# A change to a kernel

A Trainium2 kernel in Tile. Each change is traced through the code before it is run; then its result is given, and at the end why.

## The inputs

From the reference program:

~~~python
D_MODEL = 1024
BATCH = 1
SEQ = 512
DEPTH = 2
N_HEADS = 16
HEAD_DIM = D_MODEL // N_HEADS
HD = N_HEADS * HEAD_DIM
D_FF = ((8 * D_MODEL + 3 * 256 - 1) // (3 * 256)) * 256
PLE_DIM = 256
BLOCK_Q = 128
N_A = DEPTH // 2
N_B = DEPTH - N_A
EPS = 1e-6
kernel_name = 'yoco_stickbreak_fox_hybrid'
_drawn_inputs = setup_inputs
def setup_inputs(seed: int = 0) -> dict:
    key = jax.random.key(seed)
    ks = jax.random.split(key, 20)
    f32 = jnp.float32
    def w(k, shape, fan_in, extra=1.0):
        return jax.random.normal(k, shape, f32) * (fan_in ** -0.5) * extra
    def gain(k, shape):
        return 1.0 + 0.05 * jax.random.normal(k, shape, f32)
    res_scale = (2.0 * DEPTH) ** -0.5
    return {
        'x': jax.random.normal(ks[0], (BATCH, SEQ, D_MODEL), f32),
        'p': jax.random.normal(ks[1], (DEPTH, BATCH, SEQ, PLE_DIM), f32),
        'attn_norm_g': gain(ks[2], (DEPTH, D_MODEL)),
        'sb_w_qkv': w(ks[3], (N_A, D_MODEL, 3 * HD), D_MODEL),
        'sb_w_o': w(ks[4], (N_A, HD, D_MODEL), HD, res_scale),
        'shared_norm_g': gain(ks[5], (D_MODEL,)),
        'shared_w_kvf': w(ks[6], (D_MODEL, 2 * HD + N_HEADS), D_MODEL),
        'shared_b_f': 0.1 * jax.random.normal(ks[7], (N_HEADS,), f32),
        'shared_k_norm_g': gain(ks[8], (HEAD_DIM,)),
        'fox_w_q': w(ks[9], (N_B, D_MODEL, HD), D_MODEL),
        'fox_q_norm_g': gain(ks[10], (N_B, HEAD_DIM)),
        'fox_w_o': w(ks[11], (N_B, HD, D_MODEL), HD, res_scale),
        'ffn_norm_g': gain(ks[12], (DEPTH, D_MODEL)),
        'ffn_w_gu': w(ks[13], (DEPTH, D_MODEL, 2 * D_FF), D_MODEL),
        'ffn_w_d': w(ks[14], (DEPTH, D_FF, D_MODEL), D_FF, res_scale),
        'ple_norm_g': gain(ks[15], (DEPTH, D_MODEL)),
        'ple_w_gate': w(ks[16], (DEPTH, D_MODEL, D_MODEL), D_MODEL),
        'ple_w_proj': w(ks[17], (DEPTH, PLE_DIM, D_MODEL), PLE_DIM, res_scale),
    }
def setup_inputs(seed=0):
    import zlib
    import numpy as np
    out = dict(_drawn_inputs(seed))
    spreads = {}
    factors = {'attn_norm_g': 2.671,
     'shared_norm_g': 3.205,
     'shared_b_f': 5.806,
     'shared_k_norm_g': 8.0,
     'fox_q_norm_g': 6.839,
     'ple_norm_g': 8.0}
    for name, (base, spread) in spreads.items():
        noise = np.random.default_rng([zlib.crc32(name.encode()), seed]).standard_normal(out[name].shape)
        drawn = base * np.exp(spread * noise) if base else spread * noise
        out[name] = __import__('jax').numpy.asarray(drawn.astype(out[name].dtype))
    for name, factor in factors.items():
        out[name] = (out[name] * factor).astype(out[name].dtype)
    return out
~~~

## The kernel

This version passes the check below.

~~~python
from contextlib import ExitStack, nullcontext
import numpy as np
import concourse.bass as bass
import concourse.tile as tile
from concourse import mybir
from concourse.masks import make_identity
from concourse._compat import with_exitstack
F32 = mybir.dt.float32
F32R = mybir.dt.float32r
AF = mybir.ActivationFunctionType
ALU = mybir.AluOpType
PSUM = bass.MemoryType.PSUM
P = 128
S = 512
ND = 8
NF = 22
NH = 16
NP = 8
EPS = 1e-6
EXPLN = "natural_log_exp_and_others"
LASTS = [(0, 384), (384, 128)]
FULL = [(0, 512)]
G_ATTN = (0, 32)
G_FFN = (8, 40)
G_PLE = (16, 48)
G_SHARED = 24
C_KG, C_QG, C_BF = 56, 57, 58
NG = 60
WO_SPLIT = 4
I32 = mybir.dt.int32
BF16 = mybir.dt.bfloat16
def run(steps):
    while True:
        try:
            next(steps)
        except StopIteration as e:
            return e.value
class Filler:
    def __init__(self):
        self.queue = []
    def add(self, name, steps):
        self.queue.append((name, steps))
    def pump(self, n):
        while n > 0 and self.queue:
            try:
                next(self.queue[0][1])
                n -= 1
            except StopIteration:
                self.queue.pop(0)
                n -= 1
    def finish(self, name):
        while any(q[0] == name for q in self.queue):
            self.pump(1)
    def drain(self):
        while self.queue:
            self.pump(1)
@with_exitstack
def trunk(ctx, tc, xT, pT, small, wf, wall, out, dump=None):
    nc = tc.nc
    dump = dump or {}
    const = ctx.enter_context(tc.tile_pool(name="const", bufs=1))
    res = ctx.enter_context(tc.tile_pool(name="res", bufs=1))
    wpool = ctx.enter_context(tc.tile_pool(name="wpool", bufs=3))
    tp = ctx.enter_context(tc.tile_pool(name="tp", bufs=4))
    ppool = {}
    dpool = ctx.enter_context(tc.tile_pool(name="dpool", bufs=1, space=bass.MemoryType.DRAM))
    sm = const.tile([P, NG], F32, name="sm")
    nc.sync.dma_start(sm, small)
    h = []
    for k in range(ND):
        h.append(res.tile([P, S], F32, name=f"h{k}", tag=f"h{k}"))
    ident = const.tile([P, P], F32, name="ident")
    make_identity(nc, ident)
    identb = const.tile([P, P], BF16, name="identb")
    nc.vector.tensor_copy(identb, ident)
    masks = []
    for i, (op, fill) in enumerate(((ALU.is_gt, -1.0e30), (ALU.is_ge, 1.0e30))):
        mf = tp.tile([P, S], F32, name="mf", tag="ta")
        nc.gpsimd.memset(mf[:, :P], 0.0)
        nc.gpsimd.affine_select(out=mf[:, :P], in_=mf[:, :P], pattern=[[1, P]], compare_op=op,
                                fill=fill, base=0, channel_multiplier=-1)
        mb = const.tile([P, P], BF16, name=f"mask{i}")
        nc.vector.tensor_copy(mb, mf[:, :P])
        masks.append(mb)
    one = const.tile([P, 1], F32, name="one")
    nc.vector.memset(one, 1.0)
    gq8 = const.tile([P, 1], F32, name="gq8")
    nc.vector.tensor_scalar_mul(gq8, sm[:, C_QG:C_QG + 1], -0.125)
    def table(name):
        tc.keep_in_program_order(nc.scalar.preload_act_table_set(name))
    def minus(out, a, b):
        nc.vector.tensor_tensor(out, a, b.bitcast(F32), ALU.subtract)
    raws, units = {}, {}
    gains = {}
    state = {"unit": 0, "block": 0, "low": "vector"}
    NU = wall.shape[0]
    def fetch(u):
        raws[u] = wpool.tile([P, 1024], F32, name=f"raw{u}", tag="raw", bufs=2)
        nc.sync.dma_start(raws[u], wall[u])
    def load_unit(u):
        if u not in raws:
            fetch(u)
        raw = raws.pop(u)
        wh = wpool.tile([P, 1024], F32R, name=f"wh{u}", tag="wh", bufs=WBUFS)
        wl = wpool.tile([P, 1024], F32R, name=f"wl{u}", tag="wl", bufs=WBUFS)
        if u in gains:
            c0, nk = gains[u]
            n = 1024 // nk
            for k in range(nk):
                c, g = slice(k * n, (k + 1) * n), sm[:, c0 + k:c0 + k + 1]
                nc.scalar.activation(wh[:, c], raw[:, c], AF.Copy, scale=g)
                nc.vector.scalar_tensor_tensor(wl[:, c], raw[:, c], g, wh[:, c].bitcast(F32),
                                               ALU.mult, ALU.subtract)
        else:
            nc.scalar.copy(wh, raw)
            if state["low"] == "dma":
                nc.scalar.activation(wl, raw, AF.Copy, scale=-1.0)
                nc.gpsimd.dma_start(wl, wall[u], accum_op=ALU.add)
            else:
                minus(wl, raw, wh)
        units[u] = (wh, wl)
    def block(b, nb=1):
        u = b // 8
        while state["unit"] <= min(u + AHEAD, NU - 1):
            load_unit(state["unit"])
            state["unit"] += 1
        wh, wl = units[u]
        c = (b % 8) * P
        return wh[:, c:c + nb * P], wl[:, c:c + nb * P]
    def take(n):
        b = state["block"]
        state["block"] = b + n
        return b
    bh = [res.tile([P, ND, S], F32R, name=f"bh{i}", tag=f"bh{i}") for i in range(2)]
    bl = [res.tile([P, ND, S], F32R, name=f"bl{i}", tag=f"bl{i}") for i in range(2)]
    acc = res.tile([P, S], F32, name="acc")
    def emit_x(k, buf, gcol, square=True, c0=0, cn=S):
        c = slice(c0, c0 + cn)
        xh, xl, x = bh[buf][:, k, c], bl[buf][:, k, c], h[k][:, c]
        if gcol is None:
            nc.scalar.copy(xh, x)
            minus(xl, x, xh)
        else:
            g = sm[:, gcol + k:gcol + k + 1]
            nc.scalar.activation(xh, x, AF.Copy, scale=g)
            nc.vector.scalar_tensor_tensor(xl, x, g, xh.bitcast(F32), ALU.mult, ALU.subtract)
        if square:
            add_square(k, c0, cn)
    def add_square(k, c0=0, cn=S):
        c = slice(c0, c0 + cn)
        if k == 0:
            nc.scalar.activation(acc[:, c], h[k][:, c], AF.Square)
        else:
            sq = tp.tile([P, S], F32, name="sq", tag="ta")
            nc.scalar.activation(sq[:, :cn], h[k][:, c], AF.Square)
            nc.vector.tensor_tensor(acc[:, c], acc[:, c], sq[:, :cn], ALU.add)
    def newton(m, n, i):
        r = tp.tile([P, n], F32, name="r", tag=f"r{i}")
        u = tp.tile([P, n], F32, name="u", tag=f"u{i}")
        nc.vector.tensor_single_scalar(u.bitcast(I32), m.bitcast(I32), 1, op=ALU.arith_shift_right)
        nc.vector.tensor_scalar(r.bitcast(I32), u.bitcast(I32), -1.0, float(0x5F3759DF),
                                op0=ALU.mult, op1=ALU.add)
        for _ in range(3):
            nc.vector.tensor_tensor(u, r, r, ALU.mult)
            nc.vector.scalar_tensor_tensor(u, u, -0.5, m, ALU.mult, ALU.mult)
            nc.vector.scalar_tensor_tensor(r, u, 1.5, r, ALU.add, ALU.mult)
        return r
    def pin(mm, first):
        if first:
            tc.keep_in_program_order(mm)
    def norm_sums(pool=None, tag="d"):
        ps = (pool or ppool["d"]).tile([P, S], F32, name="ssq", tag=tag)
        for j in range(4):
            pin(nc.tensor.matmul(ps[:, j:j + 1], acc[:, j * P:(j + 1) * P], one, start=True, stop=True),
                j == 0)
        m = tp.tile([P, 4], F32, name="m", tag="m")
        nc.vector.tensor_scalar(m, ps[:, :4], 1.0 / 1024, EPS, op0=ALU.mult, op1=ALU.add)
        return m, newton(m, 4, 4)
    def norm_spread(r, pool, tag):
        pb = pool.tile([P, S], F32, name="pb", tag=tag)
        for j in range(4):
            pin(nc.tensor.matmul(pb[:, j * P:(j + 1) * P], r[:, j:j + 1].to_broadcast([P, P]), ident,
                                 start=True, stop=True), j == 0)
        rb = tp.tile([P, S], F32, name="rb", tag="rb", bufs=1)
        nc.scalar.copy(rb, pb)
        return rb
    def norm_bounce(r):
        row = dpool.tile([4, P], F32, name="row", tag="row", bufs=2)
        nc.sync.dma_start(row.rearrange("j p -> p j"), r)
        rb = tp.tile([P, S], F32, name="rb", tag="rb", bufs=1)
        nc.sync.dma_start(rb, row.rearrange("j p -> (j p)").unsqueeze(0).to_broadcast([P, S]))
        return rb
    def mm3(ps, wblk, xh, xl, first, last):
        wh, wl = wblk
        nc.tensor.matmul(ps, wh, xh, start=first, stop=False)
        nc.tensor.matmul(ps, wh, xl, start=False, stop=False)
        nc.tensor.matmul(ps, wl, xh, start=False, stop=last)
    def dense_steps(b0, xs, c0=0, cn=S):
        ps = ppool["d"].tile([P, S], F32, name="ps", tag="d")
        for i, (xh, xl) in enumerate(xs):
            mm3(ps[:, :cn], block(b0 + i), xh[:, c0:c0 + cn], xl[:, c0:c0 + cn],
                i == 0, i == len(xs) - 1)
            if i < len(xs) - 1:
                yield
        return ps
    def dense(*args):
        return run(dense_steps(*args))
    def operand(buf, ks=range(ND)):
        return [(bh[buf][:, k, :], bl[buf][:, k, :]) for k in ks]
    def grow(n, ps, c0=0, cn=S):
        nc.vector.tensor_tensor(h[n][:, c0:c0 + cn], h[n][:, c0:c0 + cn], ps[:, :cn], ALU.add)
    def ffn(layer, buf, g_next):
        last = layer == 1
        with tc.tile_pool(name=f"pf{layer}", bufs=8, space=PSUM, reuse_waits="tile") as ppool["d"], \
                tc.tile_pool(name=f"ffn{layer}", bufs=1, reuse_waits="tile") as fp, \
                tc.tile_pool(name=f"fft{layer}", bufs=2, reuse_waits="tile") as ft:
            NO = NF - ND
            eh = fp.tile([P, NO, S], F32R, name="eh")
            el = fp.tile([P, NO, S], F32R, name="el")
            acts = operand(1 - buf) + [(eh[:, f, :], el[:, f, :]) for f in range(NO)]
            xs = operand(buf)
            table("silu_and_others")
            rb = None
            waiting = []
            def gated():
                f, g, u = waiting.pop(0)
                s = ft.tile([P, S], F32, name="s", tag="s")
                nc.vector.tensor_tensor(s, g, rb, ALU.mult)
                nc.scalar.activation(s, s, AF.Silu)
                nc.vector.tensor_tensor(s, s, u, ALU.mult)
                nc.vector.tensor_tensor(s, s, rb, ALU.mult)
                ah, al = acts[f]
                nc.scalar.copy(ah, s)
                minus(al, s, ah)
            for f in range(NF):
                g = dense(take(8), xs)
                u = dense(take(8), xs)
                waiting.append((f, g, u))
                if f == 0:
                    m, r = norm_sums()
                elif f == 1:
                    rb = norm_bounce(r)
                    gated()
                    gated()
                else:
                    gated()
            table("sigmoid_and_others")
            pf = ft.tile([P, 2, S], F32, name="pf", tag="pf", bufs=1)
            ph = ft.tile([P, 2, S], F32R, name="ph", tag="ph", bufs=1)
            pl = ft.tile([P, 2, S], F32R, name="pl", tag="pl", bufs=1)
            nc.sync.dma_start(pf, pT[layer].rearrange("p (k s) -> p k s", k=2))
            nc.scalar.copy(ph, pf)
            minus(pl, pf, ph)
            for n in range(ND):
                grow(n, dense(take(NF), acts))
                emit_x(n, buf, G_PLE[layer])
            dumph(f"h_ffn{layer}")
            px = [(ph[:, k, :], pl[:, k, :]) for k in range(2)]
            tiles = [(n, 0, S) for n in range(ND)]
            tiles[-1:] = [(ND - 1, c0, cn) for c0, cn in LASTS]
            def gate():
                n, c0, cn, pp, pg = waiting.pop(0)
                s = ft.tile([P, S], F32, name="s", tag="s")
                nc.vector.tensor_tensor(s[:, :cn], pg[:, :cn], rb[:, c0:c0 + cn], ALU.mult)
                nc.scalar.activation(s[:, :cn], s[:, :cn], AF.Sigmoid)
                nc.vector.tensor_tensor(s[:, :cn], s[:, :cn], pp[:, :cn], ALU.mult)
                grow(n, s, c0, cn)
                if last:
                    nc.sync.dma_start(out[:, n * S + c0:n * S + c0 + cn], h[n][:, c0:c0 + cn])
                else:
                    emit_x(n, 1 - buf, g_next, True, c0, cn)
            blocks = [take(10) for n in range(ND)]
            for i, (n, c0, cn) in enumerate(tiles):
                if i == 0:
                    pp = dense(blocks[n], px, c0, cn)
                pg = dense(blocks[n] + 2, xs, c0, cn)
                if i > 0:
                    pp = dense(blocks[n], px, c0, cn)
                waiting.append((n, c0, cn, pp, pg))
                if i == 0:
                    m, r = norm_sums()
                elif i == 1:
                    rb = norm_bounce(r)
                    gate()
                    gate()
                else:
                    gate()
            dumph(f"h_ple{layer}")
    def dumph(name):
        if name in dump:
            for k in range(ND):
                nc.sync.dma_start(dump[name][:, k * S:(k + 1) * S], h[k])
    def attention(layer, buf):
        stick = layer == 0
        mask = masks[layer]
        xs = operand(buf)
        with tc.tile_pool(name=f"pa{layer}", bufs=1, space=PSUM, reuse_waits="tile") as pa, \
                tc.tile_pool(name=f"pz{layer}", bufs=ZB[layer], space=PSUM, reuse_waits="tile") as pz, \
                tc.tile_pool(name=f"pd{layer}", bufs=3, space=PSUM, reuse_waits="tile") as ppool["d"], \
                tc.tile_pool(name=f"at1{layer}", bufs=1, reuse_waits="tile") as a1, \
                tc.tile_pool(name=f"at2{layer}", bufs=2, reuse_waits="tile") as a2:
            w3h = a1.tile([P, 512], F32R, name="w3h")
            w3l = a1.tile([P, 512], F32R, name="w3l")
            w2h = a1.tile([P, 640], F32R, name="w2h")
            w2l = a1.tile([P, 640], F32R, name="w2l")
            w1h = a1.tile([P, 256], F32R, name="w1h")
            w1l = a1.tile([P, 256], F32R, name="w1l")
            nc.gpsimd.memset(w2h[:, 512:640].bitcast(F32), 0.0)
            nc.gpsimd.memset(w2l[:, 512:640].bitcast(F32), 0.0)
            vq = {}
            def by_token(xs, emit, halves=((0,), (1,))):
                b = take(16)
                for hs in halves:
                    pss = {t2: ppool["d"].tile([P, 2, 256], F32, name="psv", tag="d") for t2 in hs}
                    for k in range(ND):
                        wh, wl = block(b + 2 * k, 2)
                        for t2, ps in pss.items():
                            for st in range(2):
                                c = (t2 * 2 + st) * P
                                xh, xl = xs[k][0][:, c:c + P], xs[k][1][:, c:c + P]
                                first = k == 0 and st == 0
                                lastk = k == ND - 1 and st == 1
                                nc.tensor.matmul(ps[:, st], xh, wh, start=first, stop=False)
                                nc.tensor.matmul(ps[:, st], xh, wl, start=False, stop=False)
                                nc.tensor.matmul(ps[:, st], xl, wh, start=False, stop=lastk)
                        if k < ND - 1:
                            yield
                    for t2, ps in pss.items():
                        emit(t2 * 2, ps)
                    if hs[-1] == 0:
                        yield
            def value_tile(q):
                vq[q] = a2.tile([P, 4, 4, 2, 64], F32R, name="v", tag="v")
                return vq[q]
            def keep_values(v, r):
                def emit(t0, ps):
                    src = ps.rearrange("p s (a d) -> p s a d", a=4)
                    if r is None:
                        vh, vl = v[:, t0:t0 + 2, :, 0, :], v[:, t0:t0 + 2, :, 1, :]
                        nc.scalar.copy(vh, src)
                        minus(vl, src, vh)
                    else:
                        for st in range(2):
                            rc = r[:, t0 + st:t0 + st + 1]
                            vh, vl = v[:, t0 + st, :, 0, :], v[:, t0 + st, :, 1, :]
                            nc.scalar.activation(vh, src[:, st], AF.Copy, scale=rc)
                            nc.vector.scalar_tensor_tensor(vl, src[:, st], rc, vh.bitcast(F32),
                                                           ALU.mult, ALU.subtract)
                return emit
            def values(q, r):
                yield from by_token(xs, keep_values(value_tile(q), r))
            if stick:
                ys = operand(1 - buf)
                held = []
                run(by_token(ys, lambda t0, ps: held.append((t0, ps)), ((0, 1),)))
                m, r = norm_sums(pz, "z")
                keep = keep_values(value_tile(0), r)
                for t0, ps in held:
                    keep(t0, ps)
                v1 = by_token(ys, keep_values(value_tile(1), r))
                for _ in range(6):
                    next(v1)
                rb = norm_spread(r, pz, "z")
                run(v1)
                def normalise():
                    for k in range(ND):
                        y = tp.tile([P, S], F32, name="y", tag="ta")
                        nc.vector.scalar_tensor_tensor(
                            y, h[k], sm[:, G_ATTN[0] + k:G_ATTN[0] + k + 1], rb, ALU.mult, ALU.mult)
                        nc.scalar.copy(xs[k][0], y)
                        minus(xs[k][1], y, xs[k][0])
                        yield
                norm = normalise()
            oh, ol = bh[1 - buf], bl[1 - buf]
            if not stick:
                wfr = tp.tile([P, S], F32, name="wfr", tag="ta")
                nc.sync.dma_start(wfr[:, :P], wf)
                w3 = wfr[:, :P].rearrange("p (k n) -> p k n", k=8)
                nc.vector.tensor_tensor(
                    w3, w3, sm[:, G_SHARED:G_SHARED + 8].unsqueeze(2).to_broadcast([P, 8, 16]), ALU.mult)
                wfs = tp.tile([P, S], F32R, name="wfs", tag="ta")[:, :384].rearrange("p (k n) -> p k n", k=8)
                nc.gpsimd.memset(wfs.bitcast(F32), 0.0)
                nc.scalar.copy(wfs[:, :, :16], w3)
                minus(wfs[:, :, 32:48], w3, wfs[:, :, :16])
            def forget():
                fps = ppool["d"].tile([P, S], F32, name="fps", tag="d")
                for k in range(ND):
                    last = k == ND - 1
                    if not last:
                        nc.tensor.matmul(fps[:48], wfs[:, k, :], xs[k][0], start=k == 0, stop=False)
                    nc.tensor.matmul(fps[:16], wfs[:, k, :16], xs[k][1], start=False, stop=False)
                    if last:
                        nc.tensor.matmul(fps[:48], wfs[:, k, :], xs[k][0], start=False, stop=True)
                zf = tp.tile([P, S], F32, name="zf", tag="ta")
                nc.scalar.copy(zf[:16], fps[32:48])
                nc.vector.tensor_tensor(zf[:16], zf[:16], fps[:16], ALU.add)
                nc.vector.tensor_tensor(zf[:16], zf[:16], rb[:16], ALU.mult)
                nc.vector.tensor_scalar_add(zf[:16], zf[:16], sm[:16, C_BF:C_BF + 1])
                ef = tp.tile([P, S], F32, name="ef", tag="ta")
                nc.scalar.activation(ef[:16], zf[:16], AF.Abs)
                nc.scalar.activation(ef[:16], ef[:16], AF.Exp, scale=-1.0)
                nc.scalar.activation(ef[:16], ef[:16], AF.Ln, bias=1.0)
                nc.vector.scalar_tensor_tensor(zf[:16], zf[:16], 0.0, ef[:16], ALU.min, ALU.subtract)
                gex = tp.tile([P, S], F32, name="gex", tag="ta")[:16]
                nc.vector.tensor_tensor_scan(gex, zf[:16], zf[:16], 0.0, ALU.add, ALU.bypass)
                nc.vector.tensor_tensor(gex, zf[:16], gex, ALU.subtract)
                if "gex" in dump:
                    nc.sync.dma_start(dump["gex"], gex)
                gdram = dpool.tile([16, S], F32, name="gdram")
                nc.sync.dma_start(gdram, gex)
                return gdram
            dd = {}
            def put(p, qs, qsc, ks, ksc):
                qd = [a2.tile([P, S], F32R, name="qd", tag="qd", bufs=4) for _ in range(2)]
                kd = [a2.tile([P, S], F32R, name="kd", tag="kd", bufs=4) for _ in range(2)]
                ke = [a2.tile([P, S], F32R, name="ke", tag="ke", bufs=4) for _ in range(2)]
                mine = [slice(0, 64), slice(64, 128)]
                other = [slice(64, 128), slice(0, 64)]
                def sc(s, i):
                    return s if isinstance(s, float) else s[mine[i]]
                def split(hi, hp, lo, lp, x, scale):
                    for i in range(2):
                        nc.scalar.activation(hi[i][hp[i]], x[mine[i]], AF.Copy, scale=sc(scale, i))
                    for i in range(2):
                        nc.vector.scalar_tensor_tensor(lo[i][lp[i]], x[mine[i]], sc(scale, i),
                                                       hi[i][hp[i]].bitcast(F32), ALU.mult, ALU.subtract)
                def put_q(qs):
                    split(qd, mine, qd, other, qs, qsc)
                def put_k(ks):
                    split(ke, mine, kd, mine, ks, ksc)
                    for i in range(2):
                        for a, b in ((kd, ke), (ke, kd)):
                            nc.gpsimd.dma_start(a[i][other[i]].bitcast(F32), b[i][mine[i]].bitcast(F32))
                k = yield from ks
                put_k(k)
                yield
                q = yield from qs
                put_q(q)
                for i in range(2):
                    dd[2 * p + i] = (qd[i], kd[i], ke[i])
            def qk(p):
                kb, qb = take(8), take(8)
                yield from put(p, dense_steps(qb, xs), 0.125, dense_steps(kb, xs), 1.0)
            def raw_qk(p):
                kb, qb = take(8), take(8)
                def steps(b):
                    g = dense_steps(b, ys)
                    for i in range(ND):
                        try:
                            next(g)
                        except StopIteration as e:
                            ps = e.value
                        else:
                            if i % 4 == 2:
                                next(norm, None)
                            yield
                    t = tp.tile([P, S], F32, name="qk0", tag="ta")
                    nc.vector.tensor_tensor(t, ps, rb, ALU.mult)
                    next(norm, None)
                    return t
                yield from put(p, steps(qb), 0.125, steps(kb), 1.0)
                if p == RAW_PAIRS - 1:
                    run(norm)
            qn = {}
            tok = {"r": None}
            def group(g, before=None):
                for what in "qk":
                    t = a2.tile([P, 4, 256], F32, name="qn", tag="qn" + what, bufs=1)
                    qn[g, what] = t
                    def emit(t0, ps):
                        flat = ps.rearrange("p s (a d) -> p (s a) d", a=4)
                        sq = tp.tile([P, 8, 64], F32, name="sqn", tag="ta")
                        nc.scalar.activation(sq, flat, AF.Square)
                        mm = tp.tile([P, 8], F32, name="mm", tag="mm")
                        nc.vector.tensor_reduce(mm, sq, mybir.AxisListType.X, ALU.add)
                        m3 = mm.rearrange("p (s a) -> p s a", s=2)
                        nc.vector.scalar_tensor_tensor(
                            m3, m3, 1.0 / 64, tok["em"][:, t0:t0 + 2].unsqueeze(2).to_broadcast([P, 2, 4]),
                            ALU.mult, ALU.add)
                        r2 = tp.tile([P, 8], F32, name="r2", tag="r2")
                        u2 = tp.tile([P, 8], F32, name="u2", tag="u2")
                        nc.scalar.activation(r2, mm, AF.Ln)
                        nc.scalar.activation(r2, r2, AF.Exp, scale=-0.5)
                        nc.vector.tensor_tensor(u2, r2, r2, ALU.mult)
                        nc.vector.scalar_tensor_tensor(u2, u2, -0.5, mm, ALU.mult, ALU.mult)
                        nc.vector.scalar_tensor_tensor(r2, u2, 1.5, r2, ALU.add, ALU.mult)
                        nc.vector.tensor_tensor(
                            t[:, t0:t0 + 2].rearrange("p s (a d) -> p (s a) d", a=4), flat,
                            r2.unsqueeze(2).to_broadcast([P, 8, 64]), ALU.mult)
                    if what == "q" and before is not None:
                        held = []
                        yield from by_token(xs, lambda t0, ps: held.append((t0, ps)), ((0, 1),))
                        before()
                        for a in held:
                            emit(*a)
                    else:
                        yield from by_token(xs, emit)
                    if what == "q":
                        yield
            def expand(p):
                def turned(what):
                    def f():
                        ps = pz.tile([P, S], F32, name="qt", tag="n", bufs=1)
                        for st in range(4):
                            nc.tensor.transpose(ps[:, st * P:(st + 1) * P],
                                                qn[p // 2, what][:, st, (p % 2) * P:(p % 2 + 1) * P], ident)
                        return ps
                        yield
                    return f()
                yield from put(p, turned("q"), gq8, turned("k"), sm[:, C_KG:C_KG + 1])
            def scores(zt, c, n, d, j, s0):
                qd, kd, ke = d
                t = slice(j * P, (j + 1) * P)
                nc.tensor.matmul(zt[:, c:c + n], qd[:, t], ke[:, s0:s0 + n], start=True, stop=False)
                nc.tensor.matmul(zt[:, c:c + n], qd[:, t], kd[:, s0:s0 + n], start=False, stop=False)
                cm = c + j * P - s0
                nc.tensor.matmul(zt[:, cm:cm + P], identb, mask, start=False, stop=True)
            TILES = [[(0, 0, 512)], [(1, 0, 384)], [(2, 0, 256), (3, 256, 128)]]
            ww = {}
            def front(hd):
                d = dd.pop(hd)
                ws = {}
                if not stick:
                    gb = a2.tile([P, S], F32, name="gb", tag="gb")
                    nc.gpsimd.dma_start(gb, gdram[hd:hd + 1, :].to_broadcast([P, S]))
                for ti, segs in enumerate(TILES):
                    n = sum(sg[2] for sg in segs)
                    z = pz.tile([P, S], F32, name="z", tag="z")
                    if ti == 2:
                        scores(z, 128, 256, d, 3, 256)
                    scores(z, 0, segs[0][2], d, segs[0][0], segs[0][0] * P)
                    z = z[:, :n]
                    w = a2.tile([P, S], F32, name="w", tag="w", bufs=WB[layer])
                    if stick:
                        e = tp.tile([P, S], F32, name="e", tag="ta")
                        nc.scalar.activation(e[:, :n], z, AF.Sigmoid, scale=-1.0)
                        nc.scalar.activation(w[:, :n], z, AF.Sigmoid)
                        for j, c, m in segs:
                            nc.vector.tensor_tensor_scan(e[:, c:c + m], e[:, c:c + m], e[:, c:c + m], 1.0,
                                                         ALU.mult, ALU.bypass)
                            nc.vector.tensor_tensor(w[:, c + 1:c + m], w[:, c + 1:c + m],
                                                    e[:, c:c + m - 1], ALU.mult)
                    else:
                        mx = a2.tile([P, 4], F32, name="mx", tag="mx", bufs=4)
                        ns = len(segs)
                        for si, (j, c, m) in enumerate(segs):
                            nc.vector.tensor_tensor_reduce(
                                w[:, c:c + m], z[:, c:c + m], gb[:, j * P:], 1.0, 3.0e38,
                                ALU.add, ALU.min, mx[:, si:si + 1])
                        for si, (j, c, m) in enumerate(segs):
                            nc.scalar.activation(w[:, c:c + m], w[:, c:c + m], AF.Exp, scale=-1.0,
                                                 bias=mx[:, si:si + 1], accum_out=mx[:, 2 + si:3 + si])
                        nc.vector.reciprocal(mx[:, 2:2 + ns], mx[:, 2:2 + ns])
                        for si, (j, c, m) in enumerate(segs):
                            nc.scalar.activation(w[:, c:c + m], w[:, c:c + m], AF.Copy,
                                                 scale=mx[:, 2 + si:3 + si])
                    for j, c, m in segs:
                        ws[j] = (w, c)
                    if ti < 2:
                        yield
                ww[hd] = ws
            at = {}
            def back(hd):
                ws = ww.pop(hd)
                p, i = hd // 2, hd % 2
                if i == 0:
                    at[p] = a2.tile([P, S], F32, name="at", tag="at", bufs=1)
                po = pa.tile([P, S], F32, name="po", tag="v")
                v = vq[hd // 4]
                def blk(j, s):
                    w, c = ws[j]
                    return w[:, c + (s - j) * P:c + (s - j + 1) * P]
                groups = [
                    ([(j, 3) for j in range(4)], w3h, w3l, [(3, 0, 512)]),
                    ([(j, 2) for j in range(3)] + [(0, 0)], w2h, w2l, [(2, 0, 384), (0, 384, 256)]),
                    ([(0, 1), (1, 1)], w1h, w1l, [(1, 0, 256)]),
                ]
                def turn(gi):
                    blks, th, tl, uses = groups[gi]
                    n = len(blks) * P
                    pt = pa.tile([P, S], F32, name="pt", tag="t", bufs=TB[layer])
                    for bi, (j, s) in enumerate(blks):
                        nc.tensor.transpose(pt[:, bi * P:(bi + 1) * P], blk(j, s), ident)
                    nc.scalar.copy(th[:, :n], pt[:, :n])
                    minus(tl[:, :n], pt[:, :n], th[:, :n])
                def product(gi, low):
                    blks, th, tl, uses = groups[gi]
                    for s, c, m in uses:
                        vv = v[:, s, hd % 4].rearrange("p a d -> p (a d)")
                        nc.tensor.matmul(po[:, :m], vv, (tl if low else th)[:, c:c + m],
                                         start=gi == 0 and not low, stop=gi == 2 and low)
                turn(0)
                yield
                turn(1)
                yield
                product(0, False)
                yield
                turn(2)
                yield
                product(1, False)
                product(0, True)
                yield
                product(2, False)
                product(1, True)
                product(2, True)
                mine = slice(64 * i, 64 * i + 64)
                other = slice(64 - 64 * i, 128 - 64 * i)
                a = at[p]
                nc.scalar.copy(a[mine], po[other])
                nc.vector.tensor_tensor(a[mine], a[mine], po[mine], ALU.add)
                if i == 1:
                    nc.scalar.copy(oh[:, p, :], a)
                    minus(ol[:, p, :], a, oh[:, p, :])
            state["low"] = LOW[layer]
            fill = Filler()
            if stick:
                run(raw_qk(0))
            else:
                def sums():
                    m, tok["r"] = norm_sums()
                    tok["em"] = a1.tile([P, 4], F32, name="em")
                    nc.vector.tensor_scalar_mul(tok["em"], m, EPS)
                run(group(0, sums))
                rb = norm_bounce(tok["r"])
                run(expand(0))
                gdram = forget()
            for e in attn_order(layer)[3 if stick else 2:]:
                i = int(e[1:])
                fill.add(e, (raw_qk(i) if i < RAW_PAIRS else qk(i)) if e[0] == "p" else expand(i) if e[0] == "e" else
                         group(i) if e[0] == "g" else values(i, tok["r"]))
            def first_part():
                for n in range(ND):
                    ps = yield from dense_steps(take(WO_SPLIT), operand(1 - buf, range(WO_SPLIT)))
                    grow(n, ps)
                    yield
            run(front(0))
            with (tc.manual_schedule(engines={mybir.EngineType.PE}) if PIN[layer] else nullcontext()):
                for hd in range(NH):
                    if hd == 2 * WO_SPLIT:
                        fill.add("wo", first_part())
                    if hd + 1 < NH:
                        fill.finish(f"{'p' if stick else 'e'}{(hd + 1) // 2}")
                        f = front(hd + 1)
                    else:
                        f = iter(())
                    if hd % 4 == 0:
                        fill.finish(f"v{hd // 4}")
                    g = back(hd)
                    for what, n in STEPS[layer]:
                        next(f if what == "f" else g, None)
                        fill.pump(n)
                    run(g)
            fill.drain()
            state["low"] = "vector"
            if "o" in dump:
                nc.sync.dma_start(dump["o"].rearrange("p (k s) -> p k s", k=8), oh.bitcast(F32))
            late = operand(1 - buf, range(WO_SPLIT, NP))
            bs = [take(len(late)) for n in range(ND)]
            early = []
            for n in range(2):
                ps = ppool["d"].tile([P, S], F32, name="ps", tag="d")
                for i, (xh, xl) in enumerate(late[:-1]):
                    mm3(ps, block(bs[n] + i), xh, xl, i == 0, False)
                early.append(ps)
            for n in range(ND):
                if n < len(early):
                    ps = early[n]
                    mm3(ps, block(bs[n] + len(late) - 1), *late[-1], False, True)
                else:
                    ps = dense(bs[n], late)
                grow(n, ps)
                emit_x(n, buf, G_FFN[layer])
            dumph(f"h_att{layer}")
    for i, b in enumerate(unit_kinds(1)):
        if b is not None:
            gains[U_LAYER1 + i] = {"a0": (G_ATTN[1], 4), "a1": (G_ATTN[1] + 4, 4),
                                   "s0": (G_SHARED, 4), "s1": (G_SHARED + 4, 4)}[b]
    table("sigmoid_and_others")
    for k in range(ND):
        nc.sync.dma_start(h[k], xT[:, k * S:(k + 1) * S])
        if k in (0, 4):
            fetch(k // 4)
    for k in range(ND):
        emit_x(k, 1, G_ATTN[0], False)
        if k in (0, 4):
            load_unit(state["unit"])
            state["unit"] += 1
    for k in range(ND):
        add_square(k)
    attention(0, 0)
    ffn(0, 0, None)
    if "stop1" in dump:
        return
    table(EXPLN)
    attention(1, 1)
    ffn(1, 1, None)
AHEAD = 3
WBUFS = 4
LOW = ("vector", "vector")
ZB = (2, 1)
TB = (2, 2)
WB = (6, 4)
RAW_PAIRS = 2
PIN = (0, 0)
STEPS = [
    [("f", 1), ("f", 1), ("f", 2), ("g", 2), ("g", 1), ("g", 1), ("g", 1), ("g", 2), ("g", 1)],
    [("f", 1), ("f", 2), ("g", 2), ("f", 2), ("g", 1), ("g", 1), ("g", 1), ("g", 2), ("g", 2)],
]
def attn_order(layer):
    if layer == 0:
        return ["v0", "v1", "p0", "p1", "p2", "p3", "v2", "p4", "p5", "v3", "p6", "p7"]
    return ["g0", "e0", "v0", "e1", "g1", "e2", "v1", "e3", "g2", "e4", "v2", "e5", "g3", "e6", "v3", "e7"]
def unit_kinds(layer):
    r = []
    for e in attn_order(layer):
        r += {"v": ["s0", "s1"], "p": ["q", "k"], "g": ["a0", "a1", "s0", "s1"], "e": []}[e[0]]
    return r
U_ATT = 24 + 8
U_FFN = 44 + 22
U_PLE = 10
U_LAYER1 = U_ATT + U_FFN + U_PLE
def tiles(w):
    K, N = w.shape
    return w.reshape(K // P, P, N // P, P).transpose(0, 2, 1, 3)
def layout(i):
    f = {k: np.asarray(v) for k, v in i.items()}
    blocks = []
    def ntile(t, n):
        blocks.extend(t[k, n] for k in range(t.shape[0]))
    def attn(layer, wq, wk, wv, wo):
        tq, tk, tv, to = map(tiles, (wq, wk, wv, wo))
        for e in attn_order(layer):
            i = int(e[1:])
            for t in {"v": [tv], "g": [tq, tk]}.get(e[0], []):
                for k in range(ND):
                    blocks.extend((t[k, 2 * i], t[k, 2 * i + 1]))
            if e[0] == "p":
                ntile(tk, i)
                ntile(tq, i)
        for ks in (range(WO_SPLIT), range(WO_SPLIT, NP)):
            for n in range(ND):
                blocks.extend(to[k, n] for k in ks)
    for layer in range(2):
        if layer == 0:
            w = f["sb_w_qkv"][0]
            attn(0, w[:, :1024], w[:, 1024:2048], w[:, 2048:], f["sb_w_o"][0])
        else:
            w = f["shared_w_kvf"]
            attn(1, f["fox_w_q"][0], w[:, :1024], w[:, 1024:2048], f["fox_w_o"][0])
        tgu, td = tiles(f["ffn_w_gu"][layer]), tiles(f["ffn_w_d"][layer])
        for t in range(NF):
            ntile(tgu, t)
            ntile(tgu, NF + t)
        for n in range(ND):
            ntile(td, n)
        tg, tp = tiles(f["ple_w_gate"][layer]), tiles(f["ple_w_proj"][layer])
        for n in range(ND):
            ntile(tp, n)
            ntile(tg, n)
    wall = np.stack(blocks).reshape(-1, 8, P, P).transpose(0, 2, 1, 3).reshape(-1, P, 1024)
    def back(a, n):
        return a[::-1].T.reshape(n, P, S).transpose(1, 0, 2).reshape(P, n * S)
    def cols(g):
        return g.reshape(ND, P).T
    small = np.zeros((P, NG), np.float32)
    for l in range(2):
        for nm, c in (("attn_norm_g", G_ATTN), ("ffn_norm_g", G_FFN), ("ple_norm_g", G_PLE)):
            small[:, c[l]:c[l] + ND] = cols(f[nm][l])
    small[:, G_SHARED:G_SHARED + ND] = cols(f["shared_norm_g"])
    small[:, C_KG] = np.tile(f["shared_k_norm_g"], 2)
    small[:, C_QG] = np.tile(f["fox_q_norm_g"][0], 2)
    small[:NH, C_BF] = f["shared_b_f"]
    wfl = f["shared_w_kvf"][:, 2048:].reshape(ND, P, NH).transpose(1, 0, 2).reshape(P, ND * NH)
    c = np.ascontiguousarray
    return {
        "in_x_dram": c(back(f["x"][0], ND)),
        "in_p_dram": c(np.stack([back(f["p"][l, 0], 2) for l in range(2)])),
        "in_small_dram": small,
        "in_wf_dram": c(wfl),
        "in_w_dram": c(wall),
    }
def kernel(**inputs):
    import concourse.bacc as _bacc
    from concourse.bass_utils import run_bass_kernel_spmd as _run
    nc = _bacc.Bacc("TRN2", target_bir_lowering=False, num_devices=1)
    arrays = layout(inputs)
    args = [nc.dram_tensor(n, a.shape, mybir.dt.from_np(a.dtype), kind="ExternalInput").ap()
            for n, a in arrays.items()]
    o = nc.dram_tensor("out_0_dram", (P, ND * S), F32, kind="ExternalOutput").ap()
    with tile.TileContext(nc) as tc:
        trunk(tc, *args, o)
    r = _run(nc, [arrays], core_ids=[0])
    got = r.results[0]["out_0_dram"]
    return np.ascontiguousarray(
        got.reshape(P, ND, S).transpose(2, 1, 0).reshape(S, ND * P)[::-1])[None]
~~~

## The check

Each version is built for the chip and then run in the instruction-level simulator with its race detector on. The run must end, and the outputs must be finite and agree with the reference within bounds. A version can fail by a data race, a semaphore race, a deadlock, NaN or inf, wrong values, a read of memory that it has not written, or a refusal by the build. The simulator fills memory that was never written with NaN and refuses most reads of bytes that still belong to an earlier tile. Tile gives a tile its slot at its first write; tiles of one tag take their slots in the order in which the code first writes them, while other ready work may be reordered; a deadlock over slots is found when the kernel is built.

## Change 1, to the kernel above

~~~diff
--- before.py
+++ after.py
@@ -308,6 +308,7 @@
             nc.gpsimd.memset(w2h[:, 512:640].bitcast(F32), 0.0)
             nc.gpsimd.memset(w2l[:, 512:640].bitcast(F32), 0.0)
             vq = {}
+            tok = {}
             def by_token(xs, emit, halves=((0,), (1,))):
                 b = take(16)
                 for hs in halves:
@@ -335,42 +336,31 @@
             def keep_values(v, r):
                 def emit(t0, ps):
                     src = ps.rearrange("p s (a d) -> p s a d", a=4)
-                    if r is None:
-                        vh, vl = v[:, t0:t0 + 2, :, 0, :], v[:, t0:t0 + 2, :, 1, :]
-                        nc.scalar.copy(vh, src)
-                        minus(vl, src, vh)
-                    else:
-                        for st in range(2):
-                            rc = r[:, t0 + st:t0 + st + 1]
-                            vh, vl = v[:, t0 + st, :, 0, :], v[:, t0 + st, :, 1, :]
-                            nc.scalar.activation(vh, src[:, st], AF.Copy, scale=rc)
-                            nc.vector.scalar_tensor_tensor(vl, src[:, st], rc, vh.bitcast(F32),
-                                                           ALU.mult, ALU.subtract)
+                    for st in range(2):
+                        rc = r[:, t0 + st:t0 + st + 1]
+                        vh, vl = v[:, t0 + st, :, 0, :], v[:, t0 + st, :, 1, :]
+                        nc.scalar.activation(vh, src[:, st], AF.Copy, scale=rc)
+                        nc.vector.scalar_tensor_tensor(vl, src[:, st], rc, vh.bitcast(F32),
+                                                       ALU.mult, ALU.subtract)
                 return emit
             def values(q, r):
                 yield from by_token(xs, keep_values(value_tile(q), r))
             if stick:
-                ys = operand(1 - buf)
                 held = []
-                run(by_token(ys, lambda t0, ps: held.append((t0, ps)), ((0, 1),)))
+                run(by_token(xs, lambda t0, ps: held.append((t0, ps)), ((0, 1),)))
                 m, r = norm_sums(pz, "z")
+                tok["r"] = r
+                for sign in (1, -1):
+                    tok[sign] = a1.tile([P, 4], F32, name=f"rq{sign + 1}")
+                    nc.vector.tensor_scalar_mul(tok[sign], r, sign * 0.125)
                 keep = keep_values(value_tile(0), r)
                 for t0, ps in held:
                     keep(t0, ps)
-                v1 = by_token(ys, keep_values(value_tile(1), r))
+                v1 = by_token(xs, keep_values(value_tile(1), r))
                 for _ in range(6):
                     next(v1)
                 rb = norm_spread(r, pz, "z")
                 run(v1)
-                def normalise():
-                    for k in range(ND):
-                        y = tp.tile([P, S], F32, name="y", tag="ta")
-                        nc.vector.scalar_tensor_tensor(
-                            y, h[k], sm[:, G_ATTN[0] + k:G_ATTN[0] + k + 1], rb, ALU.mult, ALU.mult)
-                        nc.scalar.copy(xs[k][0], y)
-                        minus(xs[k][1], y, xs[k][0])
-                        yield
-                norm = normalise()
             oh, ol = bh[1 - buf], bl[1 - buf]
             if not stick:
                 wfr = tp.tile([P, S], F32, name="wfr", tag="ta")
@@ -394,7 +384,7 @@
                 zf = tp.tile([P, S], F32, name="zf", tag="ta")
                 nc.scalar.copy(zf[:16], fps[32:48])
                 nc.vector.tensor_tensor(zf[:16], zf[:16], fps[:16], ALU.add)
-                nc.vector.tensor_tensor(zf[:16], zf[:16], rb[:16], ALU.mult)
+                nc.vector.tensor_tensor(zf[:16], zf[:16], tok["rb"][:16], ALU.mult)
                 nc.vector.tensor_scalar_add(zf[:16], zf[:16], sm[:16, C_BF:C_BF + 1])
                 ef = tp.tile([P, S], F32, name="ef", tag="ta")
                 nc.scalar.activation(ef[:16], zf[:16], AF.Abs)
@@ -407,7 +397,7 @@
                 if "gex" in dump:
                     nc.sync.dma_start(dump["gex"], gex)
                 gdram = dpool.tile([16, S], F32, name="gdram")
-                nc.sync.dma_start(gdram, gex)
+                nc.gpsimd.dma_start(gdram, gex)
                 return gdram
             dd = {}
             def put(p, qs, qsc, ks, ksc):
@@ -440,29 +430,13 @@
                     dd[2 * p + i] = (qd[i], kd[i], ke[i])
             def qk(p):
                 kb, qb = take(8), take(8)
-                yield from put(p, dense_steps(qb, xs), 0.125, dense_steps(kb, xs), 1.0)
-            def raw_qk(p):
-                kb, qb = take(8), take(8)
-                def steps(b):
-                    g = dense_steps(b, ys)
-                    for i in range(ND):
-                        try:
-                            next(g)
-                        except StopIteration as e:
-                            ps = e.value
-                        else:
-                            if i % 4 == 2:
-                                next(norm, None)
-                            yield
-                    t = tp.tile([P, S], F32, name="qk0", tag="ta")
+                def keys():
+                    ps = yield from dense_steps(kb, xs)
+                    t = tp.tile([P, S], F32, name="kr", tag="ta")
                     nc.vector.tensor_tensor(t, ps, rb, ALU.mult)
-                    next(norm, None)
                     return t
-                yield from put(p, steps(qb), 0.125, steps(kb), 1.0)
-                if p == RAW_PAIRS - 1:
-                    run(norm)
+                yield from put(p, dense_steps(qb, xs), 1.0, keys(), 1.0)
             qn = {}
-            tok = {"r": None}
             def group(g, before=None):
                 for what in "qk":
                     t = a2.tile([P, 4, 256], F32, name="qn", tag="qn" + what, bufs=1)
@@ -533,8 +507,10 @@
                     w = a2.tile([P, S], F32, name="w", tag="w", bufs=WB[layer])
                     if stick:
                         e = tp.tile([P, S], F32, name="e", tag="ta")
-                        nc.scalar.activation(e[:, :n], z, AF.Sigmoid, scale=-1.0)
-                        nc.scalar.activation(w[:, :n], z, AF.Sigmoid)
+                        for out, sign in ((e, -1), (w, 1)):
+                            for j, c, m in segs:
+                                nc.scalar.activation(out[:, c:c + m], z[:, c:c + m], AF.Sigmoid,
+                                                     scale=tok[sign][:, j:j + 1])
                         for j, c, m in segs:
                             nc.vector.tensor_tensor_scan(e[:, c:c + m], e[:, c:c + m], e[:, c:c + m], 1.0,
                                                          ALU.mult, ALU.bypass)
@@ -614,19 +590,20 @@
             state["low"] = LOW[layer]
             fill = Filler()
             if stick:
-                run(raw_qk(0))
+                run(qk(0))
             else:
                 def sums():
-                    m, tok["r"] = norm_sums()
+                    m, tok["r"] = norm_sums(pz, "z")
                     tok["em"] = a1.tile([P, 4], F32, name="em")
                     nc.vector.tensor_scalar_mul(tok["em"], m, EPS)
+                    tok["rb"] = norm_bounce(tok["r"])
+                    tok["g"] = forget()
                 run(group(0, sums))
-                rb = norm_bounce(tok["r"])
+                gdram = tok["g"]
                 run(expand(0))
-                gdram = forget()
             for e in attn_order(layer)[3 if stick else 2:]:
                 i = int(e[1:])
-                fill.add(e, (raw_qk(i) if i < RAW_PAIRS else qk(i)) if e[0] == "p" else expand(i) if e[0] == "e" else
+                fill.add(e, qk(i) if e[0] == "p" else expand(i) if e[0] == "e" else
                          group(i) if e[0] == "g" else values(i, tok["r"]))
             def first_part():
                 for n in range(ND):
@@ -657,7 +634,7 @@
             late = operand(1 - buf, range(WO_SPLIT, NP))
             bs = [take(len(late)) for n in range(ND)]
             early = []
-            for n in range(2):
+            for n in range(3):
                 ps = ppool["d"].tile([P, S], F32, name="ps", tag="d")
                 for i, (xh, xl) in enumerate(late[:-1]):
                     mm3(ps, block(bs[n] + i), xh, xl, i == 0, False)
@@ -681,7 +658,7 @@
         if k in (0, 4):
             fetch(k // 4)
     for k in range(ND):
-        emit_x(k, 1, G_ATTN[0], False)
+        emit_x(k, 0, G_ATTN[0], False)
         if k in (0, 4):
             load_unit(state["unit"])
             state["unit"] += 1
@@ -696,11 +673,10 @@
     ffn(1, 1, None)
 AHEAD = 3
 WBUFS = 4
-LOW = ("vector", "vector")
+LOW = ("dma", "vector")
 ZB = (2, 1)
 TB = (2, 2)
 WB = (6, 4)
-RAW_PAIRS = 2
 PIN = (0, 0)
 STEPS = [
     [("f", 1), ("f", 1), ("f", 2), ("g", 2), ("g", 1), ("g", 1), ("g", 1), ("g", 2), ("g", 1)],
~~~

### Trace

1. Hunks in order.
 - `tok = {}` moves up, before `by_token`.
 - `keep_values` loses its `r is None` branch.
 - The stick prologue reads `xs` instead of `ys`. It adds `tok[1]` and `tok[-1]` ([P,4] in `a1`, names rq2 and rq0) and drops `normalise`.
 - `forget` reads `tok["rb"]` and stores `gdram` from the gpsimd queue.
 - `raw_qk` goes. `qk` multiplies keys by `rb` and leaves queries raw.
 - `front` runs two Sigmoids per segment, one into `e` and one into `w`, with a per-partition scale.
 - `sums` takes its PSUM tile from `pz` tag z and now also runs `norm_bounce` and `forget`.
 - `early` holds three "d" tiles.
 - `emit_x` fills buffer 0.
 - `LOW[0]` becomes "dma"; `RAW_PAIRS` goes.

2. Names. `ys`, `norm`, `raw_qk` and `RAW_PAIRS` have no reader left. In layer 1 `rb` is never assigned; its readers are `keys` (reached only from "p" entries, which layer 1 lacks) and formerly `forget`, now on `tok["rb"]`. `for out, sign in` makes `out` local to `front`, which uses no other `out`; `gate` in `ffn` still sees the trunk argument. `gdram = tok["g"]` precedes `run(front(0))`. All names resolve.

3. Buffers in layer 0. `emit_x(k, 0, ...)` writes `bh[0]`, `bl[0]` for k=0..7; `attention(0, 0)` has `xs = operand(0)`, the same bytes. `oh, ol` are `bh[1], bl[1]`, first written in `back` at i==1. Does anything read buffer 1 sooner? `first_part` reads p=0..3 and is added at hd==8, after back(7) wrote p=3. `late` reads p=4..7 after the loop. Buffer 0 is rewritten by `emit_x(n, buf, ...)` only after the last projection read. No stale operand.

4. Scaling. xs is now gain times x without the norm.
 - Values v0..v3 all get `r`: v0 and v1 in the prologue, v2 and v3 through `values(i, tok["r"])`, set before the fill list is built.
 - Keys: `ps` is [feature, token], and `rb` holds r along the free dim, so `ps*rb` normalises per token.
 - Queries: row p of tile j is token j*128+p. `norm_sums` puts `acc[:, j*P:(j+1)*P]` contracted with `one` into column j, so `r[:, j]` is that token's factor. `tok[1]` = r/8 and `tok[-1]` = -r/8 restore the lost 0.125 and the sign.
 - Mask: -1e30 is added before the scale. r is positive, so about -1.25e29 r goes to sigmoid 0 for w and 1 for e, as masking needs. The algebra agrees.

5. Segments in `front`. ti=0: (0,0,512). ti=1: (1,0,384). ti=2: (2,0,256) and (3,256,128), with column 2 of the scale over 0..255 and column 3 over 256..383. The scan reads exactly those ranges, and the multiply stays inside them. In ti=2 `scores(z, 128, 256, d, 3, 256)` precedes `scores(z, 0, ...)`; the second start covers 0..255 and leaves keys 384..511 of query tile 3 in 256..383. Each Sigmoid scale is a [P,1] SBUF operand, which ScalarE accepts.

6. Do rq0 and rq2 share one slot in `a1` with bufs=1? `mask0` and `mask1` in `const` are both live without a tag, distinguished by name alone; the new tiles likewise have two names. Growth is a few hundred bytes at most; layer 0's pools add to roughly 200 KiB of about 208, a margin above 5 KiB. Space holds.

7. Lifetime of `r`: tag r4, four buffers. Calls run attention 0, two in ffn 0, attention 1, and only then ffn 1 wraps to the first slot. v2 and v3 are long finished. `rb` has one buffer; the next allocation is ffn 0's `norm_bounce`, after all key multiplies. Closed.

8. `forget` inside `sums`. At `before()` two psv tiles are held in "d" (3 slots), and `fps` takes the third. `norm_sums` moved to z (1 slot), free before any front. `fps` needs only `wfs` and `xs`; its evacuation needs `tok["rb"]`, which comes from that norm. Nothing there waits on the held tiles. Tag "ta" has 4 slots: wfr, wfs, zf, ef, then gex takes wfr's slot, free after `minus(wfs[:, :, 32:48], w3, ...)`. The later sqn takes wfs's slot after the fps matmuls. No cycle. PSUM in layer 1: 3 + 2 + 3 = 8 banks.

9. `gdram` is written by a gpsimd DMA and read by gpsimd DMAs. The Trainium skill states that one queue does not order two DMAs; a completion wait is required. `gdram` is a `dpool` tile, so its write and its reads in `front` are tracked accesses and get that wait.

10. Three early tiles. bs[0] = 224, so n=0,1 sit in unit 28 and n=2 in unit 29. `block(bs[2])` with AHEAD 3 loads unit 32, the fifth after 28, with WBUFS=4. Unit 28 is still read by `block(bs[0]+3)` and `block(bs[1]+3)`. Does that deadlock? Unit 32's first write waits for those matmuls. They need unit 28 (loaded), PSUM tiles already held, and `oh[:, 7]`, produced by back(15) earlier. None needs unit 32. Unit 32's ACT copy takes its slot once they are done. `dense(bs[3], late)` needs a "d" slot, freed by `grow(0, ...)`. It ends.

11. LOW "dma". `wh` is rounded raw; `wl` starts as Copy with scale -1.0, equal to -wh since rounding is symmetric, then `nc.gpsimd.dma_start(wl, wall[u], accum_op=ALU.add)` adds the full weight, giving raw - wh. Accumulate and cast are both features the skill allows only on the gpsimd queue, which is the one used. The ACT write, the accumulate and the matmul reads touch one tile, so each waits for the previous one. Each element is named once per DMA. Units with `gains` belong to layer 1; "vector" returns after `fill.drain()`, and units loaded under "dma" end around 31, before layer 1. Remaining doubt: whether the builder accepts accumulate together with float32r, and whether the source is cast before the add, which would zero `wl`. The printed code does not decide it.

12. `put` with scale 1.0 is a float, so `sc` returns it. `t` is SBUF; in1 `ke[i][mine[i]]` starts at the same partition 0 or 64 as `t[mine[i]]`. For queries x is in PSUM, so there is one PSUM input. Block order stays kb then qb, as `layout` lays them out.

13. Weighing. No certain fault was found. The riskiest new access is the accumulating DMA into `wl`, ordered by tile tracking after `nc.scalar.activation(wl, raw, AF.Copy, scale=-1.0)`. The leftover risks are a refusal of that DMA or a lost low part. The forecast is a pass.

Verdict before the run: it passes the check (chance of passing: 77 in 100).

### Result

The version passed the check.

## Why change 1 passed

A near version deadlocked:

~~~text
DeadlockException: Deadlock detected!
Tile rq_329 (needed by I-330, InstTensorScalarPtr from kernel.py::355) is waiting for a slot of tag 'rq' (without tag= or offset=, a tile's tag is its name) of pool 'at10' (bufs=1); all of that tag's slots are held by rq_327.
Tile z_570 (needed by I-571, InstMatmult from kernel.py::488) is waiting for a slot of tag 'z' (without tag= or offset=, a tile's tag is its name) of pool 'pz0' (bufs=2); all of that tag's slots are held by z_550, z_560.
Tile ps_944 (needed by I-952, InstMatmult from kernel.py::195) is waiting for a slot of tag 'd' of pool 'pd0' (bufs=3); all of that tag's slots are held by ps_603, ps_755, ps_845.
[cut]
~~~

From that version to this one:

~~~diff
--- before.py
+++ after.py
@@ -352,5 +352,5 @@
                 tok["r"] = r
                 for sign in (1, -1):
-                    tok[sign] = a1.tile([P, 4], F32, name="rq")
+                    tok[sign] = a1.tile([P, 4], F32, name=f"rq{sign + 1}")
                     nc.vector.tensor_scalar_mul(tok[sign], r, sign * 0.125)
                 keep = keep_values(value_tile(0), r)
~~~

The likeliest break is the loop that makes two one-slot tiles, both live to the last head. `at10` has bufs=1, and by the message's rule "without tag= or offset=, a tile's tag is its name". With `name=f"rq{sign + 1}"` the tags are rq2 (sign 1) and rq0 (sign -1), one slot each, so neither waits for the other.

The near version gave both the name "rq". `rq_327`, likely `tok[1]`, took the only slot, and `rq_329`, likely `tok[-1]`, could not make its first write, the `tensor_scalar_mul`. The slot of `tok[1]` frees only after the last `front` has read it in `scale=tok[sign][:, j:j + 1]`. Every `front` also needs `tok[-1]` for `e`, which cannot be written before that. The message shows the backlog: `z_550` and `z_560` hold both slots of 'z', likely because the Sigmoid into `e` cannot read them, and 'd' is full behind them. Separate names cut the first wait.

The other added risk, the layer 0 accumulate into `wl`, passes in the simulator; its behaviour on a chip was not run.

The trace in hindsight. Step 6 decided it: it asked whether rq0 and rq2 share a slot and closed that on their two names, which the near version's message confirms.

Step 8, "its evacuation needs `tok["rb"]`": `fps` is read only by the copy into `zf` and by the add after it, and the multiply by `tok["rb"]` then reads `zf` alone, so `fps` frees without that norm; the conclusion there stands.

Step 10, "the fifth after 28": unit 32 is the fourth after 28, and with WBUFS=4 it takes unit 28's slot; the conclusion there stands.

Step 11, "end around 31": the last `first_part` block is 223, in unit 27, and AHEAD 3 reaches unit 30; unit 31 is loaded after `state["low"] = "vector"`.

Step 11 left open whether the builder accepts the float32r accumulate and whether the low part survives. The pass settles the first, and the second only within the check's bounds in the simulator.

To carry over. When a change creates tiles in a Python loop from a bufs=1 pool without a tag, check that their names differ if a later instruction needs both alive, since the name is the tag.
